# Prologue of layer 0 reworked: x tile loads spread among the adaLN weight loads, early w_in prefetch, and the first projection split by token group

A Trainium2 kernel in Tile, reviewed for correctness before it was run.

## The reference

~~~python
import math
import jax, jax.numpy as jnp
from jax import lax
import numpy as np
D_MODEL = 1024
BATCH = 1
SEQ = 128
DEPTH = 2
DEC_BATCH = 1
DEC_SEQ = 1024
PAST_LEN = 128
GRID_W = 64
BRANCH_W = 512
N_BRANCH = 3
SSM_P = 16
SSM_G = BRANCH_W // SSM_P
SSM_N = 64
N_DIR = 2
FOURIER_GROUPS = 4
FOURIER_C = BRANCH_W // FOURIER_GROUPS
HEAD_DIM = 64
N_HEADS = BRANCH_W // HEAD_DIM
N_KV = 2
KV_GROUP = N_HEADS // N_KV
KV_W = N_KV * HEAD_DIM
Q_BLOCK = 128
ROPE_THETA = 10000.0
EPS = 1e-6
DT_MIN = 1e-3
DT_MAX = 1e-1
SPLITS = (BRANCH_W, 2 * BRANCH_W, 3 * BRANCH_W, 4 * BRANCH_W, 5 * BRANCH_W,
          5 * BRANCH_W + KV_W, 5 * BRANCH_W + 2 * KV_W)
IN_WIDTH = 6 * BRANCH_W + 2 * KV_W
kernel_name = 'hybrid_s5_fnet_gqa_diffusion_step'
def rmsnorm(x, g):
    x32 = x.astype(jnp.float32)
    y = x32 * lax.rsqrt(jnp.mean(x32 * x32, axis=-1, keepdims=True) + EPS)
    return (y * g.astype(jnp.float32)).astype(x.dtype)
def adaln(cvec, w, b):
    m = jax.nn.silu(cvec) @ w + b
    shift, scale, gate = jnp.split(m[:, None, :], 3, axis=-1)
    return shift, scale, gate
def axial_rope(seq):
    rows = seq // GRID_W
    row = jnp.repeat(jnp.arange(rows), GRID_W).astype(jnp.float32)
    col = jnp.tile(jnp.arange(GRID_W), rows).astype(jnp.float32)
    n_freq = HEAD_DIM // 4
    inv = ROPE_THETA ** (-jnp.arange(n_freq, dtype=jnp.float32) / n_freq)
    ang = jnp.concatenate([row[:, None] * inv, col[:, None] * inv], axis=-1)
    return jnp.cos(ang), jnp.sin(ang)
def apply_rope(x, cos, sin):
    x32 = x.astype(jnp.float32)
    x1, x2 = x32[..., 0::2], x32[..., 1::2]
    c, s = cos[None, :, None, :], sin[None, :, None, :]
    out = jnp.stack([x1 * c - x2 * s, x1 * s + x2 * c], axis=-1)
    return out.reshape(x.shape).astype(x.dtype)
def blocked_attention(q, k, v):
    b, s = q.shape[0], q.shape[1]
    nblk = s // Q_BLOCK
    qb = q.reshape(b, nblk, Q_BLOCK, N_KV, KV_GROUP, HEAD_DIM).transpose(1, 0, 2, 3, 4, 5)
    scale = HEAD_DIM ** -0.5
    def one_block(qi):
        sc = jnp.einsum('bqkgd,bskd->bkgqs', qi, k).astype(jnp.float32) * scale
        p = jax.nn.softmax(sc, axis=-1).astype(v.dtype)
        return jnp.einsum('bkgqs,bskd->bqkgd', p, v)
    o = lax.map(one_block, qb)
    return o.transpose(1, 0, 2, 3, 4, 5).reshape(b, s, N_HEADS * HEAD_DIM)
def s5_discretise(a_re, a_im, log_dt, b_re, b_im):
    lam = lax.complex(a_re.astype(jnp.float32), a_im.astype(jnp.float32))
    dt = jnp.exp(log_dt.astype(jnp.float32))[:, None]
    a_bar = jnp.exp(lam * dt)
    b_mat = lax.complex(b_re.astype(jnp.float32), b_im.astype(jnp.float32))
    b_bar = ((a_bar - 1.0) / lam)[..., None] * b_mat
    return a_bar, b_bar
def s5_scan(u32, a_bar, b_bar, h0, reverse):
    bu = jnp.einsum('bsgp,gnp->bsgn', u32.astype(jnp.complex64), b_bar)
    if h0 is not None:
        first = -1 if reverse else 0
        bu = bu.at[:, first].add(a_bar * h0)
    a = jnp.broadcast_to(a_bar, bu.shape)
    def combine(e1, e2):
        a1, b1 = e1
        a2, b2 = e2
        return a1 * a2, a2 * b1 + b2
    _, hs = lax.associative_scan(combine, (a, bu), axis=1, reverse=reverse)
    return hs
def s5_mixer(u, a_re, a_im, log_dt, b_re, b_im, c_re, c_im, d_skip, h0_f, h0_b):
    b, s, _ = u.shape
    u32 = u.astype(jnp.float32).reshape(b, s, SSM_G, SSM_P)
    y = d_skip.astype(jnp.float32).reshape(SSM_G, SSM_P) * u32
    finals = []
    for d, (h0, rev) in enumerate(((h0_f, False), (h0_b, True))):
        a_bar, b_bar = s5_discretise(a_re[d], a_im[d], log_dt[d], b_re[d], b_im[d])
        hs = s5_scan(u32, a_bar, b_bar, h0, rev)
        c_mat = lax.complex(c_re[d].astype(jnp.float32), c_im[d].astype(jnp.float32))
        y = y + jnp.real(jnp.einsum('bsgn,gpn->bsgp', hs, c_mat))
        finals.append(hs[:, 0] if rev else hs[:, -1])
    return y.reshape(b, s, BRANCH_W).astype(u.dtype), finals
def fourier_mix(u):
    b, s, _ = u.shape
    u32 = u.astype(jnp.float32).reshape(b, s, FOURIER_GROUPS, FOURIER_C)
    z = jnp.real(jnp.fft.fft2(u32, axes=(1, 3), norm='ortho'))
    return z.reshape(b, s, BRANCH_W).astype(u.dtype)
def mixer_layer(x, cvec, lw, ctx_kv, ssm_h0, rope):
    (norm_g, ada_w, ada_b, w_in, a_re, a_im, log_dt, b_re, b_im, c_re, c_im, d_skip,
     glu_w, fnet_w, q_gain, k_gain, w_branch, merge_w, merge_b, w_out) = lw
    b, s, _ = x.shape
    shift, scale, gate = adaln(cvec, ada_w, ada_b)
    h = rmsnorm(x, norm_g) * (1.0 + scale) + shift
    a_in, a_gate, f_in, f_gate, q, k, v, c_gate = jnp.split(h @ w_in, SPLITS, axis=-1)
    h0_f, h0_b = (None, None) if ssm_h0 is None else ssm_h0
    ya, finals = s5_mixer(a_in, a_re, a_im, log_dt, b_re, b_im, c_re, c_im, d_skip, h0_f, h0_b)
    za = jax.nn.gelu(ya) @ glu_w
    ya = za[..., :BRANCH_W] * jax.nn.sigmoid(za[..., BRANCH_W:])
    yf = fourier_mix(f_in) @ fnet_w
    q = rmsnorm(q.reshape(b, s, N_HEADS, HEAD_DIM), q_gain)
    k = rmsnorm(k.reshape(b, s, N_KV, HEAD_DIM), k_gain)
    v = v.reshape(b, s, N_KV, HEAD_DIM)
    if rope is None:
        yc = blocked_attention(q, k, v)
    else:
        cos, sin = rope
        k_all = jnp.concatenate([apply_rope(k, cos, sin), ctx_kv[0]], axis=1)
        v_all = jnp.concatenate([v, ctx_kv[1]], axis=1)
        yc = blocked_attention(apply_rope(q, cos, sin), k_all, v_all)
    branches = jnp.stack([ya * jax.nn.silu(a_gate), yf * jax.nn.silu(f_gate),
                          yc * jax.nn.silu(c_gate)], axis=2)
    proj = jnp.einsum('bsnw,nwd->bsnd', branches, w_branch)
    g = jax.nn.sigmoid(h @ merge_w + merge_b).reshape(b, s, N_BRANCH, D_MODEL)
    merged = jnp.sum(g * proj, axis=2)
    return x + gate * (merged @ w_out), k, v, finals
def setup_inputs(seed: int = 0) -> dict:
    key = jax.random.key(seed)
    ks = jax.random.split(key, 32)
    f32 = jnp.float32
    def nrm(k, shape, scale):
        return jax.random.normal(k, shape, f32) * scale
    a_im = (math.pi * jnp.arange(SSM_N, dtype=f32))[None, None, None, :] + nrm(ks[12], (DEPTH, N_DIR, SSM_G, SSM_N), 0.01)
    return {
        'x_prompt': nrm(ks[0], (BATCH, SEQ, D_MODEL), 1.0),
        'x_sample': nrm(ks[1], (DEC_BATCH, DEC_SEQ, D_MODEL), 1.0),
        'cache_k': nrm(ks[2], (DEC_BATCH, DEPTH, PAST_LEN, N_KV, HEAD_DIM), 1.0),
        'cache_v': nrm(ks[3], (DEC_BATCH, DEPTH, PAST_LEN, N_KV, HEAD_DIM), 1.0),
        'state_ssm': nrm(ks[4], (DEC_BATCH, DEPTH, N_DIR, SSM_G, SSM_N, 2), 0.1),
        'c': nrm(ks[5], (DEC_BATCH, D_MODEL), 1.0),
        'c_ctx': nrm(ks[6], (D_MODEL,), 1.0),
        'norm_g': 1.0 + nrm(ks[7], (DEPTH, D_MODEL), 0.02),
        'ada_w': nrm(ks[8], (DEPTH, D_MODEL, 3 * D_MODEL), D_MODEL ** -0.5),
        'ada_b': nrm(ks[9], (DEPTH, 3 * D_MODEL), 0.02),
        'w_in': nrm(ks[10], (DEPTH, D_MODEL, IN_WIDTH), D_MODEL ** -0.5),
        'ssm_a_re': -0.5 + nrm(ks[11], (DEPTH, N_DIR, SSM_G, SSM_N), 0.01),
        'ssm_a_im': a_im,
        'ssm_log_dt': jax.random.uniform(ks[13], (DEPTH, N_DIR, SSM_G), f32, math.log(DT_MIN), math.log(DT_MAX)),
        'ssm_b_re': nrm(ks[14], (DEPTH, N_DIR, SSM_G, SSM_N, SSM_P), (2 * SSM_P) ** -0.5),
        'ssm_b_im': nrm(ks[15], (DEPTH, N_DIR, SSM_G, SSM_N, SSM_P), (2 * SSM_P) ** -0.5),
        'ssm_c_re': nrm(ks[16], (DEPTH, N_DIR, SSM_G, SSM_P, SSM_N), SSM_N ** -0.5),
        'ssm_c_im': nrm(ks[17], (DEPTH, N_DIR, SSM_G, SSM_P, SSM_N), SSM_N ** -0.5),
        'ssm_d': nrm(ks[18], (DEPTH, BRANCH_W), 1.0),
        'glu_w': nrm(ks[19], (DEPTH, BRANCH_W, 2 * BRANCH_W), BRANCH_W ** -0.5),
        'fnet_w': nrm(ks[20], (DEPTH, BRANCH_W, BRANCH_W), BRANCH_W ** -0.5),
        'q_gain': 1.0 + nrm(ks[21], (DEPTH, HEAD_DIM), 0.02),
        'k_gain': 1.0 + nrm(ks[22], (DEPTH, HEAD_DIM), 0.02),
        'w_branch': nrm(ks[23], (DEPTH, N_BRANCH, BRANCH_W, D_MODEL), BRANCH_W ** -0.5),
        'merge_w': nrm(ks[24], (DEPTH, D_MODEL, N_BRANCH * D_MODEL), D_MODEL ** -0.5),
        'merge_b': nrm(ks[25], (DEPTH, N_BRANCH * D_MODEL), 0.02),
        'w_out': nrm(ks[26], (DEPTH, D_MODEL, D_MODEL), D_MODEL ** -0.5),
        'final_g': 1.0 + nrm(ks[27], (D_MODEL,), 0.02),
    }
def reference(x_prompt, x_sample, cache_k, cache_v, state_ssm, c, c_ctx,
              norm_g, ada_w, ada_b, w_in, ssm_a_re, ssm_a_im, ssm_log_dt,
              ssm_b_re, ssm_b_im, ssm_c_re, ssm_c_im, ssm_d, glu_w, fnet_w,
              q_gain, k_gain, w_branch, merge_w, merge_b, w_out, final_g):
    rope = axial_rope(x_sample.shape[1])
    xp, xs = x_prompt, x_sample
    new_k, new_v, new_s = [], [], []
    for l in range(DEPTH):
        lw = (norm_g[l], ada_w[l], ada_b[l], w_in[l], ssm_a_re[l], ssm_a_im[l], ssm_log_dt[l],
              ssm_b_re[l], ssm_b_im[l], ssm_c_re[l], ssm_c_im[l], ssm_d[l], glu_w[l], fnet_w[l],
              q_gain[l], k_gain[l], w_branch[l], merge_w[l], merge_b[l], w_out[l])
        xp, k_l, v_l, fin = mixer_layer(xp, c_ctx[None, :], lw, None, None, None)
        new_k.append(k_l)
        new_v.append(v_l)
        new_s.append(jnp.stack([jnp.stack([jnp.real(hf), jnp.imag(hf)], axis=-1) for hf in fin], axis=1))
        st = state_ssm[:, l].astype(jnp.float32)
        h0 = lax.complex(st[..., 0], st[..., 1])
        xs, _, _, _ = mixer_layer(xs, c, lw, (cache_k[:, l], cache_v[:, l]), (h0[:, 0], h0[:, 1]), rope)
    y_prompt = rmsnorm(xp, final_g)
    y_sample = rmsnorm(xs, final_g)
    new_cache_k = jnp.stack(new_k, axis=1)
    new_cache_v = jnp.stack(new_v, axis=1)
    new_state_ssm = jnp.stack(new_s, axis=1)
    return (y_prompt, y_sample, new_cache_k, new_cache_v, new_state_ssm)
_drawn_inputs = setup_inputs
def setup_inputs(seed=0):
    import zlib
    import numpy as np
    out = dict(_drawn_inputs(seed))
    spreads = {}
    factors = {'cache_k': 8.0,
     'cache_v': 7.47,
     'state_ssm': 4.549,
     'norm_g': 3.037,
     'ssm_a_re': 4.04,
     'q_gain': 8.0,
     'k_gain': 3.278,
     'merge_b': 8.0,
     'final_g': 3.083}
    for name, (base, spread) in spreads.items():
        noise = np.random.default_rng([zlib.crc32(name.encode()), seed]).standard_normal(out[name].shape)
        drawn = base * np.exp(spread * noise) if base else spread * noise
        out[name] = __import__('jax').numpy.asarray(drawn.astype(out[name].dtype))
    for name, factor in factors.items():
        out[name] = (out[name] * factor).astype(out[name].dtype)
    return out
~~~

## The kernel before

This version passed the check below.

Parts that the change does not touch are left out, as marked.

~~~python
import math
from contextlib import ExitStack, contextmanager
import numpy as np
import concourse.bass as bass
import concourse.tile as tile
from concourse import mybir
F = mybir.dt.float32
R = mybir.dt.float32r
AF = mybir.ActivationFunctionType
OP = mybir.AluOpType
AX = mybir.AxisListType
PSUM = bass.MemoryType.PSUM
DRAM = bass.MemoryType.DRAM
D = 1024
DEPTH = 2
SP = 128
SL = 1024
NT = SP + SL
BW = 512
KD = D // 128
HD = 64
NH = 8
NG = 32
SP_P = 16
NSTATE = 64
EPS = 1e-6
TS = [(0, 384), (384, 384), (768, 384)]
C_AIN, C_AG, C_FIN, C_FG, C_Q, C_KV, C_CG = 0, 512, 1024, 1536, 2048, 2560, 2816
TWO_PI = 2.0 * math.pi
MAGIC = 12582912.0
# ... lines 31 to 35 left out
def shape_constants():
# ... lines 37 to 61 left out
    col = np.tile(np.arange(64), SL // 64).astype(np.float32)
# ... lines 63 to 73 left out
    k["sel"] = np.tile(np.eye(2, dtype=np.float32), (2, 1))
    return k
PACE = (1, 1)
HGB = 3
HELD = 2
NA = 1
QT = 20
def drive(*gens):
    live = [[0.0, g, float(t)] for g, t in gens]
    while live:
# ... lines 84 to 88 left out
class Program:
    def __init__(self, ctx, tc, I, O, dbg=None):
        self.ctx, self.tc, self.nc, self.I, self.O, self.dbg = ctx, tc, tc.nc, I, O, dbg or {}
        self.perm = ctx.enter_context(tc.tile_pool(name="perm", bufs=1))
        self.ps = ctx.enter_context(tc.tile_pool(name="ps", bufs=1, space=PSUM))
        self.dp = ctx.enter_context(tc.tile_pool(name="dr", bufs=1, space=DRAM))
        self.hh, self.hl = {}, {}
    def sb(self, tag, shape, dtype=F, bufs=1, pool=None):
        return (pool or self.perm).tile(shape, dtype, name=tag, tag=tag, bufs=bufs)
# ... lines 98 to 103 left out
    def pst(self, tag, shape=(128, 512), dtype=F):
        return self.ps.tile(list(shape), dtype, name=tag, tag=tag, bufs={"pd": 2, "pt": 2, "pv": 1, "pa": 1}[tag])
    def dma(self, out, in_):
        if in_.dtype == R:
            out, in_ = out.bitcast(F), in_.bitcast(F)
        return self.nc.sync.dma_start(out, in_)
    def debug(self, name, ap, sl=None):
        if name in self.dbg:
            o = self.dbg[name]
            self.dma(o if sl is None else o[sl], ap)
    def act(self, out, in_, func=AF.Copy, bias=None, scale=None, accum=None):
        kw = {}
        if bias is not None:
# ... lines 117 to 145 left out
    def setup(self):
# ... lines 147 to 153 left out
        for i in range(4):
            nc.vector.tensor_copy(self.fold[32 * i:32 * i + 32], self.ident[32 * i:32 * i + 32, 32 * i:32 * i + 32])
        self.fold4 = self.sb("fold4", [128, 2], pool=self.xp)
        nc.vector.tensor_reduce(self.fold4, self.ident.rearrange("p (q c) -> p c q", c=32)[:, 0:2], axis=AX.X, op=OP.add)
        self.half9 = self.sb("half", [128, 9])
# ... lines 159 to 162 left out
        for i, vs in enumerate(vecs):
            n = sum(k for _, _, k in vs)
            st = self.sb(f"fvst{i}", [n, 128], pool=self.xp)
            col = self.sb(f"fv{i}", [128, n])
            off = 0
            for nm, ap, k in vs:
                (pdma if i else self.dma)(st[off:off + k], ap.rearrange("l (k p) -> (l k) p" if len(ap.shape) == 2 else "(k p) -> k p", p=128))
                m = k // DEPTH
                for l in range(1 if len(ap.shape) == 1 else DEPTH):
                    self.fv[nm, l] = col[:, off + m * l:off + m * l + (m if len(ap.shape) == 2 else k)]
                off += k
            ps = self.pst("pv")
            self.tr(ps[:, :n], st)
            self.act(col, ps[:, :n])
            if i == 0:
                self.load_x(0, 3)
        self.mods = {}
        self.silp = self.sb("silp", [128, KD, 32], pool=self.xp)
        nc.gpsimd.memset(self.silp, 0.0)
        self.silc = self.sb("silc", [128, KD, 2])
        sc = self.silc
        self.act(sc[:, :, 0], self.fv["c_ctx", 0], AF.Silu)
        self.act(sc[:, :, 1], self.fv["c", 0], AF.Silu)
        nc.vector.tensor_copy(self.silp[:, :, 0:2], sc)
        self.hmb = []
        for l in range(DEPTH):
            t = self.sb(f"hmb{l}", [128, 24])
            nc.vector.tensor_scalar(t, self.fv["merge_b", l], 0.5, None, op0=OP.mult)
            self.hmb.append(t)
        self.dmask = self.sb("dmask", [128, 16])
        pdma(self.dmask, I["dmask"])
        self.identr = self.sb("identr", [128, 128], R)
        pdma(self.identr, I["ident"])
        self.xT_d = [self.dp.tile([D, NT], F, name=f"xTd{l}") for l in range(DEPTH)]
    def vec_cols(self, v):
        st = self.sb("fgst", [8, 128], pool=self.xp)
        self.dma(st, v.rearrange("(k p) -> k p", p=128))
        ps = self.pst("pv")
        self.tr(ps[:, :8], st)
        col = self.sb("fg", [128, 8], pool=self.xp)
        self.act(col, ps[:, :8])
        return col
    def wload(self, ap):
        nk = ap.shape[0] // 128
        st = self.sb("wst", [128, 4, 128], bufs=4)
        self.dma(st[:, :nk], ap.rearrange("(k p) n -> p k n", p=128))
        return st, nk
    def wsplit(self, st, nk):
# ... lines 211 to 215 left out
    def dense_start(self):
        self.blocks, self.units, self.uload, self.usplit, self.upos = [], [], {}, {}, 0
        self.nl = self.nsplit = 0
    def dense_add(self, blocks):
        for b in blocks:
            b["u"] = []
            for ap in b["w"]:
                b["u"].append(len(self.units))
                self.units.append(ap)
            self.blocks.append(b)
    def dense_ahead(self, u, la=3, sa=1):
        while self.nl < min(len(self.units), u + la + 1):
            self.uload[self.nl] = self.wload(self.units[self.nl])
            self.nl += 1
        while self.nsplit < min(len(self.units), u + sa + 1):
            self.usplit[self.nsplit] = self.wsplit(*self.uload.pop(self.nsplit))
            self.nsplit += 1
    def dense(self, n):
        for _ in range(n):
            b = self.blocks.pop(0)
            u0 = b["u"][0]
            nk = b["nk"]
            if b.get("pre"):
                b["pre"]()
            js = b.get("js", (0, 1, 2))
            for j in js:
                w = TS[j][1]
                ps = self.pst("pd")
# ... lines 244 to 251 left out
                b["evac"](j, ps[:, :w])
                if j == js[-1]:
                    for u in b["u"]:
                        self.usplit.pop(u)
                yield 4 * 3 * 163
    def ada_alloc(self, l):
        if l not in self.mods:
            mod = self.sb(f"mod{l}", [128, 24, 2])
            A = self.sb(f"modA{l}", [128, 8, 2])
            self.mods[l] = dict(mod=mod, A=A, B=mod[:, 0:8], G=mod[:, 16:24])
    def ada_load(self, l, pool, bufs, o, k):
        st = self.sb("aw", [128, 2, 512], bufs=bufs, pool=pool)
        self.dma(st, self.I["ada_w"][l, 256 * k:256 * k + 256, 512 * o:512 * o + 512].rearrange("(a p) n -> p a n", p=128))
        return st
    def ada_first_gen(self, l, pool, parts):
        self.ada_alloc(l)
        units = [(o, k) for o in parts for k in range(4)]
        bufs, ld = 7, {}
        def load(i):
            ld[i] = self.ada_load(l, pool, bufs, *units[i])
            if i % 4 == 3:
                for t in ((3,), (4, 5), (), (6, 7, 8))[i // 4]:
                    self.load_x(t, t + 1)
        for i in range(bufs):
            load(i)
        pa = self.ps.tile([128, 3, 512], F, name="pa", tag="pa", bufs=1)
        for i, (o, k) in enumerate(units):
            ps = pa[:, i // 4 % 3]
            st = ld.pop(i)
            for h in range(2):
                q = 2 * (k % 2) + h
                self.mm(ps[32 * q:32 * q + 32], self.silp[:, 2 * k + h], st[:, h], k < 2, k >= 2, tile_position=(0, 32 * q))
            if i + bufs < len(units):
                load(i + bufs)
            if k == 3:
                with self.tc.high_priority():
                    row = self.sb("adarow", [128, 512], bufs=1, pool=pool)
                    self.act(row, ps)
                    pc = self.pst("pv")
# ... lines 291 to 294 left out
    def ada_out(self, l, o, pc):
        mod, A = self.mods[l]["mod"], self.mods[l]["A"]
        s = slice(4 * o, 4 * o + 4)
        pcv = pc[:, :8].rearrange("p (m c) -> p m c", c=2)
        self.tt(mod[:, s], pcv, self.fv["ada_b", l][:, s][:, :, None].to_broadcast([128, 4, 2]), OP.add)
        if o in (2, 3):
            g = slice(4 * (o - 2), 4 * (o - 2) + 4)
            self.stt(A[:, g], mod[:, s], 1.0, self.fv["norm_g", l][:, g][:, :, None].to_broadcast([128, 4, 2]), OP.add, OP.mult)
    def ada_side_gen(self, l, pool, parts, bufs=3):
        self.ada_alloc(l)
        units = [(o, k) for o in parts for k in range(4)]
        ld = {}
        for i, (o, k) in enumerate(units):
            while len(ld) < min(bufs - 1, len(units) - i):
                u = i + len(ld)
                ld[u] = self.ada_load(l, pool, bufs, *units[u])
            st = ld.pop(i)
            if k == 0:
                acc = self.sb("aacc", [128, 2, 512], bufs=2, pool=pool)
# ... lines 314 to 332 left out
    def load_x(self, t0, t1):
        I = self.I
        if t0 == 0:
            self.xt3 = [self.sb(f"hl{j}", [128, KD, 384]).rearrange("p k n -> p (k n)").rearrange("p (t d) -> p t d", t=3) for j in range(3)]
            self.xtok = [self.xt3[t // 3][:, t % 3] for t in range(9)]
        for t in range(t0, t1):
            src = (I["x_prompt"][0] if t == 0 else I["x_sample"][0]).rearrange("(c s) d -> s c d", s=8)
            self.dma(self.xtok[t], src if t == 0 else src[t - 1])
    def x_gen(self, xT, ssq):
        scr = self.sb("hh2", [128, KD, 384]).rearrange("p k n -> p (k n)")
        for t in range(9):
# ... lines 344 to 361 left out
    def ssq_add(self, acc, j, k, x):
        if k == 0:
            self.act(acc[j], x, AF.Square)
        else:
            sq = self.sb("sq", [128, 384], bufs=2, pool=self.np_)
            self.act(sq, x, AF.Square)
            self.tt(acc[j], acc[j], sq, OP.add)
    def rstd_cols(self, ssq, n):
        ms = self.sb("ms", [128, 9], bufs=2)
        self.nc.vector.tensor_scalar(ms[:, :n], ssq, 1.0 / D, EPS, op0=OP.mult, op1=OP.add)
# ... lines 372 to 381 left out
    def rstd_of(self, acc, j):
# ... lines 383 to 385 left out
        return self.rstd_cols(ps[:, :3], 3)
    def h_tiles(self, js=(0, 1, 2)):
        for j in js:
            self.hh[j] = self.sb(f"hh{j}", [128, KD, 384], R)
            self.hl[j] = self.sb(f"hl{j}", [128, KD, 384], R)
    def h_unit(self, l, j, k, x, rb, tmp):
        A, B = self.mods[l]["A"], self.mods[l]["B"]
# ... lines 393 to 400 left out
    def xr_tile(self):
        return self.sb("xr", [128, 384], bufs=3, pool=self.np_)
    def h_gen(self, l, xT, acc, js):
        yield 4000
        for j in js:
# ... lines 406 to 409 left out
            for k in range(KD):
                self.h_unit(l, j, k, xT[:, k, 384 * j:384 * j + 384], rb, self.xr_tile())
                yield 900
    def rb_first(self, ssq, j):
        c = slice(3 * j, 3 * j + 3)
        self.tt(ssq[:, 0, c], ssq[:, 0, c], ssq[:, 1, c], OP.add)
        self.rb[j] = self.rstd_rows(self.rstd_cols(ssq[:, 0, c], 3), 3)
    def xr_first(self, xT, k):
        self.tt(self.xr0[:, k], xT[:, k, 0:384], self.rb[0], OP.mult)
    def h_first(self, xT, j, k):
        if j == 0:
            self.h_unit(0, j, k, self.xr0[:, k], None, self.xr_tile())
        else:
            self.h_unit(0, j, k, xT[:, k, 384 * j:384 * j + 384], self.rb[j], self.xr_tile())
    def rhs_h(self, k, j):
        return self.hh[j][:, k], self.hl[j][:, k]
    def colblk(self, w, c0, b, nk=8):
        return [w[512 * u:512 * u + 512, c0 + 128 * b:c0 + 128 * b + 128] for u in range(nk // 4)]
    def dma_rows(self, d, b, j, t, store):
# ... lines 429 to 435 left out
        for m, v in parts:
            self.dma(*((m, v) if store else (v, m)))
    def store_blocks(self, w, c0, nb, dst, func, rhs=None, nk=8):
        out = []
        for b in range(nb):
# ... lines 441 to 446 left out
    def ssm_setup_gen(self, l):
        nc, I, P = self.nc, self.I, self.gp
        V = nc.vector
        S = {}
# ... lines 451 to 571 left out
    def u_load(self, a_d, o):
        U = self.sb("ssU", [128, 8, 145], bufs=2, pool=self.gp)
# ... lines 574 to 585 left out
    def state_gen(self, l, a_d):
# ... lines 587 to 592 left out
        for i in range(8):
# ... lines 594 to 601 left out
            BA = self.sb("ss_BA", [128, 2, 4, 128], bufs=1, pool=self.gp)
# ... lines 603 to 608 left out
            U = Us[i // 2]
            for q in range(4):
                g = g0 + q
                ps = self.pst("pv") if q % 2 else self.ps.tile([128, 3, 512], F, name="pa", tag="pa", bufs=1)[:, 0]
# ... lines 613 to 621 left out
    def scan_gen(self, l):
        S, H = self.S, self.H
        for k in range(128):
            n = 2 if k < 16 else 1
            if n == 2:
                cur, nxt = H[:, :, :, k:k + 18:17], H[:, :, :, k + 1:k + 19:17]
                AR = S["AR"][:, :, :, None].to_broadcast([128, 2, 32, 2])
                AI = S["AI"][:, :, :, None].to_broadcast([128, 2, 32, 2])
            else:
                cur, nxt = H[:, :, :, k + 17:k + 18], H[:, :, :, k + 18:k + 19]
                AR, AI = S["AR"][:, :, :, None], S["AI"][:, :, :, None]
# ... lines 633 to 640 left out
    def finals(self, l):
        H = self.H
# ... lines 643 to 650 left out
    def ssm_out_gen(self, l, a_d, y_d):
        nc, S, H = self.nc, self.S, self.H
        tp_d = self.dp.tile([8, 128, 8, 128], F, name=f"tpd{l}")
        Er, Ei = S["EC"][:, 0], S["EC"][:, 1]
        Cr, Cn = S["Cre"], S["Cim"]
        CK = self.sb("ss_CK", [128, 2, 4, 15, 16], pool=self.gp)
# ... lines 657 to 660 left out
        def coef_gen(i):
# ... lines 662 to 664 left out
            CA = self.sb("ss_CA", [128, 2, 4, 16, 8], bufs=3, pool=self.gp)
# ... lines 666 to 677 left out
        def toeplitz(i):
# ... lines 679 to 685 left out
            KV = self.sb("ss_KV", [128, 240], bufs=2, pool=self.gp)
# ... lines 687 to 692 left out
            T = self.sb("ss_TP", [128, 4, 16, 8], bufs=2, pool=self.gp)
# ... lines 694 to 702 left out
        def out_gen(i):
# ... lines 704 to 706 left out
            Y = self.Ys
            for q in range(4):
# ... lines 709 to 711 left out
                if q % 2 == 0:
                    pp = self.pst("pv") if q else self.ps.tile([128, 3, 512], F, name="pa", tag="pa", bufs=1)[:, 0]
# ... lines 714 to 740 left out
    def qkv_tables(self, l):
# ... lines 742 to 746 left out
        CG = self.sb("qk_CG", [128, 2, 8, 64], pool=P)
        SG = self.sb("qk_SG", [128, 2, 8, 64], pool=P)
# ... lines 749 to 757 left out
    def qkv_gen(self, l, qs_d, k_d, v_d, halves):
# ... lines 759 to 761 left out
        for half in halves:
            W = [[self.sb(f"qkW{u}{p}", [128, 4, 384], R, pool=P) for p in range(2)] for u in range(2)]
# ... lines 764 to 794 left out
            def post2(t, ps, rs):
# ... lines 796 to 830 left out
                def tail():
                    if t % 3 == 0:
                        self.qpa = self.ps.tile([128, 3, 512], R, name="pa", tag="pa", bufs=1)
# ... lines 834 to 888 left out
    def k_split(self, k3, t, k_d):
        P = self.gp
# ... lines 891 to 914 left out
    def fnet_gen(self, l, f_d, zf):
        nc, P = self.nc, self.gp
        V = nc.vector
        def load(g):
            X = self.sb("fn_X", [128, NT], bufs=3, pool=P)
            self.dma(X, f_d[128 * g:128 * g + 128, :])
            return X
        def sums(X):
            EO = self.sb("fn_EO", [128, 1028], bufs=2, pool=P)
            E, O = EO[:, 0:514], EO[:, 514:1028]
# ... lines 925 to 933 left out
        def parities(E, O):
            GF = self.sb("fn_G", [128, 4, 256], bufs=2, pool=P)
# ... lines 936 to 951 left out
        for g in range(4):
            X, E, GF = nX, nE, nG
            if g < 3:
                nX = load(g + 1)
            AB = self.sb("fn_AB", [128, 2, 8, 128], R, bufs=1, pool=P)
# ... lines 957 to 973 left out
            pq = self.ps.tile([128, 3, 512], F, name="pa", tag="pa", bufs=1)
# ... lines 975 to 984 left out
            Z = self.sb("fn_X", [128, NT], bufs=3, pool=P)
            Q = self.sb("fn_Q", [128, 512], bufs=1, pool=P)
# ... lines 987 to 1015 left out
    def attn_gen(self, l, qs_d, k_d, v_d, sgc_d, zc_d):
        nc, G = self.nc, self.gp
        KV, Q, Y, PT = {}, {}, {}, {}
# ... lines 1019 to 1034 left out
        def scores(i):
            h, s = i
            K = KV["k", h // 4]
            ps = self.ps.tile([128, 3, 512], F, name="pa", tag="pa", bufs=1)
# ... lines 1039 to 1041 left out
            P = self.sb("at_P", [128, 1152], bufs=2, pool=G)
            self.softmax(ps[:, :, :384], 1152, P)
            return P
        def trans(i, P):
# ... lines 1046 to 1048 left out
            T = PT[h, s // 2]
# ... lines 1050 to 1055 left out
        def pvm(h, p):
            T = PT.pop((h, p))
# ... lines 1058 to 1065 left out
        def prompt():
# ... lines 1067 to 1077 left out
            ps = self.ps.tile([128, 3, 512], F, name="pa", tag="pa", bufs=1)
# ... lines 1079 to 1084 left out
            P = self.sb("at_P", [128, 1152], bufs=2, pool=G)
# ... lines 1086 to 1094 left out
            T = [self.sb(f"at_PT{a}", [128, 9, 256], R, pool=G).rearrange("p k n -> p (k n)") for a in range(2)]
# ... lines 1096 to 1149 left out
    def zload_gen(self, z_d, zf, dve=True, held=0):
        ld = []
        def split():
            j, b, t = ld.pop(0)
            s = slice(384 * j, 384 * j + 384)
            self.act(zf[:, 0, b, s], t)
            self.tt(zf[:, 1, b, s], t, zf[:, 0, b, s].bitcast(F), OP.subtract, e=None if dve else self.nc.gpsimd)
        for j in range(3):
            for b in range(4):
                t = self.sb(("jt", "jo")[b % 2], [128, 384], bufs=3)
                self.dma_rows(z_d, b, j, t, False)
                ld.append((j, b, t))
                if held == 0:
                    split()
                elif len(ld) == held:
                    yield 1
                    while ld:
# ... lines 1167 to 1171 left out
    def zload_landed(self, z_d, zf, tag):
        ts = []
        for j in range(3):
            for b in range(4):
                t = self.sb(tag, [128, 384], bufs=12, pool=self.gp)
                self.dma_rows(z_d, b, j, t, False)
                ts.append((j, b, t))
        for _ in range(3):
            yield 1
        for i, (j, b, t) in enumerate(ts):
            s = slice(384 * j, 384 * j + 384)
            self.act(zf[:, 0, b, s], t)
            self.tt(zf[:, 1, b, s], t, zf[:, 0, b, s].bitcast(F), OP.subtract)
# ... lines 1185 to 1187 left out
    def pool(self, attr, l, sfx=""):
        with self.tc.tile_pool(name=f"{attr}{sfx}{l}", bufs=1) as p:
            setattr(self, attr, p)
            yield
    def run_all(self, g):
        for _ in g:
            pass
    def some(self, g, n):
        for _ in range(n):
            yield next(g)
    def beside(self, a, b, n):
        for _ in a:
            yield from self.some(b, n)
        yield from b
    def run_some(self, g, n):
        for _ in range(n):
            next(g, None)
    def open_ssm(self, l):
        self.spool, self.epool = ExitStack(), ExitStack()
        self.spool.enter_context(self.pool("sp", l))
        self.epool.enter_context(self.pool("ep", l))
    def layer(self, l, cs):
        nc, I = self.nc, self.I
        w_in = I["w_in"][l]
        dt_ = lambda n, shape, ty=F: self.dp.tile(list(shape), ty, name=f"{n}{l}")
        f_d, za_d, zb_d, zc_d = (dt_(n, (512, NT)) for n in ("fd", "zad", "zbd", "zcd"))
        a_d, y_d = ((dt_(n + "p", (512, SP)), dt_(n + "l", (512, SL))) for n in ("ad", "yd"))
        sg_d = [dt_(f"sgd{i}_", (512, NT)) for i in range(3)]
        qs_d = dt_("qsd", (8, 128, NT), R)
        k_d = dt_("kd", (2, 2, 128, 1280), R)
        v_d = dt_("vd", (2, 128, 10, 128), R)
        t_d = [dt_(f"td{i}_", (D, NT)) for i in range(2)]
        self.dense_start()
        def zrhs(zf):
            return lambda k, j: (zf()[:, 0, k, 384 * j:384 * j + 384], zf()[:, 1, k, 384 * j:384 * j + 384])
        zt = {}
        def rows(d, b, j):
# ... lines 1225 to 1227 left out
        def glu_blocks():
            out = []
            for b in range(4):
# ... lines 1231 to 1234 left out
                def eva(j, ps, b=b, th=th):
                    sg = self.jt(rows(sg_d[0], b, j))
                    o = self.jo()
                    self.stt(o, th.pop(j), 1.0, ps, OP.add, OP.mult)
                    self.stt(o, o, 0.5, sg, OP.mult, OP.mult)
                    self.dma(rows(za_d, b, j), o)
                r = zrhs(lambda: zt["y"])
                out.append(dict(w=self.colblk(I["glu_w"][l], 512, b, 4), nk=4, rhs=r, evac=evb))
                out.append(dict(w=self.colblk(I["glu_w"][l], 0, b, 4), nk=4, rhs=r, evac=eva))
            return out
        def fw_blocks():
            out = []
            for b in range(4):
# ... lines 1248 to 1251 left out
                def ev(j, ps, b=b, sg=sg):
                    o = self.jo()
                    self.tt(o, ps, sg.pop(j), OP.mult)
                    self.dma(rows(zb_d, b, j), o)
                out.append(dict(w=self.colblk(I["fnet_w"][l], 0, b, 4), nk=4, rhs=zrhs(lambda: zt["f"]), evac=ev, pre=pre))
            return out
        def gate_block(n, b, th):
            def ev(j, ps):
# ... lines 1260 to 1263 left out
                else:
                    th[j] = t
            return dict(w=self.colblk(I["merge_w"][l], 1024 * n, b), nk=8, rhs=self.rhs_h, evac=ev)
        def proj_block(n, b, th, key):
            def ev(j, ps):
# ... lines 1269 to 1271 left out
                else:
                    t = self.jt(rows(th["d"], b, j)) if "d" in th else th.pop(j)
                pt = self.jt(rows(t_d[n - 1], b, j)) if n > 0 else None
                o = self.jo()
# ... lines 1276 to 1280 left out
                else:
                    self.act(self.mh[j][:, b], o, scale=0.5)
                    self.stt(self.ml[j][:, b], o, 0.5, self.mh[j][:, b].bitcast(F), OP.mult, OP.subtract)
            return dict(w=self.colblk(I["w_branch"][l, n], 0, b, 4), nk=4, rhs=zrhs(lambda: zt[key]), evac=ev)
        thc = [{} for _ in range(8)]
        tha = {"d": dt_("tha", (D, NT))}
        thb = {"d": dt_("thb", (D, NT))}
        G = self.mods[l]["G"]
        nx = {}
        def out_blocks(js):
            out = []
            for b in range(8):
                def ev(j, ps, b=b):
                    xo = nx["x"]
                    xi = self.jt(rows(self.xT_d[l], b, j))
                    for (o, w, c) in (((0, 128, 0), (128, 256, 1)) if j == 0 else ((0, 384, 1),)):
                        s = slice(384 * j + o, 384 * j + o + w)
                        self.stt(xo[:, b, s], ps[:, o:o + w], G[:, b, c:c + 1], xi[:, o:o + w], OP.mult, OP.add)
                    s = slice(384 * j, 384 * j + 384)
                    self.ssq_add(nx["acc"], j, b, xo[:, b, s])
                    if l + 1 == DEPTH:
                        self.act(xo[:, b, s], xo[:, b, s], AF.Identity, scale=self.fgain[:, b:b + 1])
                        if j == 2:
                            if b == 0:
                                pa = self.ps.tile([128, 3, 512], F, name="pa", tag="pa", bufs=1)
                                self.tail = [[pa[:, i]] for i in range(3)]
                            elif b == 4:
                                for i, tag in enumerate(("pt", "pt", "pv")):
                                    self.tail[i].append(self.pst(tag))
                            for i in range(3):
                                self.tr(self.tail[i][b // 4][:, 128 * (b % 4):128 * (b % 4) + 128], xo[:, b, 768 + 128 * i:896 + 128 * i])
                    if j == js[-1] and l + 1 < DEPTH:
                        s = slice(384 * js[0], 384 * j + 384)
                        self.dma(self.xT_d[l + 1][128 * b:128 * b + 128, s], xo[:, b, s])
                out.append(dict(w=self.colblk(I["w_out"][l], 0, b), nk=8, js=js,
                                rhs=lambda k, j: (self.mh[j][:, k], self.ml[j][:, k]), evac=ev))
            return out
        self.dense_add(self.store_blocks(w_in, C_AIN, 4, a_d, AF.Copy))
        self.dense_add(self.store_blocks(w_in, C_FIN, 4, f_d, AF.Copy))
        self.dense_add(self.store_blocks(w_in, C_AG, 4, sg_d[0], AF.Silu))
        self.dense_add(self.store_blocks(w_in, C_FG, 4, sg_d[1], AF.Silu))
        self.dense_add(self.store_blocks(w_in, C_CG, 4, sg_d[2], AF.Silu))
        self.dense_add([gate_block(0, b, tha) for b in range(8)])
        self.dense_add([gate_block(1, 0, thb)])
        self.dense_add(glu_blocks())
        self.dense_add([gate_block(1, b, thb) for b in range(1, 6)])
        self.dense_add(fw_blocks())
        self.dense_add([gate_block(1, 6, thb)])
        self.dense_add([proj_block(0, b, tha, "a") for b in range(8)])
        self.dense_add([gate_block(1, 7, thb)])
        self.dense_add([proj_block(1, b, thb, "b") for b in range(8)])
        self.dense_add([gate_block(2, b, thc[b]) for b in range(8)])
        self.dense_add([proj_block(2, b, thc[b], "c") for b in range(8)])
        self.dense_add(out_blocks((0, 1)))
        self.dense_add(out_blocks((2,)))
        run = self.run_all
        with self.spool:
            with self.epool:
                if l == 0:
                    with self.pool("gp", l, "s"):
                        drive((self.dense(4), 40), (self.ssm_setup_gen(l), 2))
                else:
                    run(self.dense(4))
                if l == 0:
                    for k in range(KD):
                        self.dma(self.xT_d[0][128 * k:128 * k + 128, :], self.xT0[:, k])
                with self.pool("gp", l, "m"):
                    drive((self.dense(4), 47), (self.state_gen(l, a_d), 29))
            with self.pool("qp", l):
                with self.pool("gp", l, "q"):
                    self.qkt = self.qkv_tables(l)
                    def qkv():
                        yield from self.qkv_gen(l, qs_d, k_d, v_d, (0,))
                        yield from self.qkv_gen(l, qs_d, k_d, v_d, (1,))
                    q = qkv()
                    self.run_some(q, 8)
                    drive((self.scan_gen(l), 103), (self.dense(12), 140))
                    drive((q, 78), (self.dense(2), 21))
                    self.finals(l)
                with self.pool("gp", l, "o"):
                    drive((self.dense(6), 12*6), (self.ssm_out_gen(l, a_d, y_d), 33), (self.qtail_gen(), QT))
        with self.pool("gp", l, "u"):
            zt["y"] = self.sb("A1", [128, 2, 4, NT], R)
            run(self.beside(self.zload_landed(y_d, zt["y"], "yl"), self.dense(1), 1))
            drive((self.dense(8), 47), (self.ada_side_gen(l, self.gp, (4, 5)), 6))
        with self.pool("gp", l, "f"):
            self.fnet_tables()
            zt["f"] = self.sb("A1", [128, 2, 4, NT], R)
            run(self.dense(1))
            drive((self.dense(3), 48), (self.fnet_gen(l, f_d, zt["f"]), 48))
        with self.pool("gp", l, "a"):
            def merges():
                yield from self.dense(5)
                zt["a"] = self.sb("A1", [128, 2, 4, NT], R)
                yield from self.beside(self.zload_gen(za_d, zt["a"], False, HELD), self.dense(1), NA)
                yield from self.dense(8)
                zt["b"] = self.sb("A1", [128, 2, 4, NT], R)
                yield from self.beside(self.zload_gen(zb_d, zt["b"], False, 2), self.dense(1), 1)
                yield from self.dense(8)
            m = merges()
            for k in self.attn_gen(l, qs_d, k_d, v_d, sg_d[2], zc_d):
                self.run_some(m, k)
            run(m)
        with self.pool("gp", l, "c"):
            zt["c"] = self.sb("A1", [128, 2, 4, NT], R)
            run(self.zload_gen(zc_d, zt["c"]))
            if l + 1 < DEPTH:
                run(self.dense(1))
                drive((self.dense(7), 41), (self.ada_side_gen(l + 1, self.gp, (2, 0, 3, 1)), 10))
            else:
                run(self.dense(8))
            self.h_tiles()
            self.mh, self.ml = dict(self.hh), dict(self.hl)
            run(self.dense(8))
        if l + 1 < DEPTH:
            self.open_ssm(l + 1)
        self.np_ = cs.enter_context(self.tc.tile_pool(name=f"np{l}", bufs=1))
        if l + 1 == DEPTH:
            self.xp = cs.enter_context(self.tc.tile_pool(name="xp2", bufs=1))
            self.fgain = self.vec_cols(I["final_g"])
        nx["x"] = self.sb("A1", [128, KD, NT])
        nx["acc"] = self.ssq_alloc()
        if l + 1 < DEPTH:
            with self.pool("gp", l + 1, "s"):
                drive((self.dense(8), 62), (self.ssm_setup_gen(l + 1), 2))
        else:
            run(self.dense(8))
        if l + 1 < DEPTH:
            side = self.h_gen(l + 1, nx["x"], nx["acc"], (0, 1))
        else:
            side = self.final_gen(nx["x"], nx["acc"], (0, 1))
        drive((self.dense(8), 31), (side, 20 if l + 1 < DEPTH else 35))
        for nm, dd in (("ad", a_d), ("yd", y_d), ("fd", f_d), ("zad", za_d), ("zbd", zb_d), ("zcd", zc_d), ("sgd0", sg_d[0]), ("td1", t_d[1])):
            if isinstance(dd, tuple):
                self.debug(f"{nm}{l}", dd[0], (slice(None), slice(0, SP)))
                self.debug(f"{nm}{l}", dd[1], (slice(None), slice(SP, NT)))
            else:
                self.debug(f"{nm}{l}", dd)
        return nx["x"], nx["acc"]
    def final_gen(self, xT, acc, js):
        nc = self.nc
        yp = self.O[0][0].rearrange("(c s) d -> s c d", s=8)
        ys = self.O[1][0].rearrange("(c s) d -> s c d", s=8)
        for j in js:
            ps = self.pst("pd" if j == 2 else "pv")
            for i in range(3):
# ... lines 1427 to 1429 left out
            for i in range(3):
                yo = self.sb("yo", [128, D], bufs=3, pool=self.xp)
                t = 3 * j + i
                for h in range(2):
                    c = slice(512 * h, 512 * h + 512)
                    if j == 2:
                        pt = self.tail[i][h]
                    else:
                        pt = self.pst("pt")
                        for k in range(4):
                            self.tr(pt[:, 128 * k:128 * k + 128], xT[:, 4 * h + k, 128 * t:128 * t + 128])
                    if h == 0:
                        self.act(yo[:, c], pt, AF.Identity, scale=r[:, i:i + 1])
                    else:
                        nc.vector.tensor_scalar(yo[:, c], pt, r[:, i:i + 1], None, op0=OP.mult)
                    self.dma((yp if t == 0 else ys[t - 1])[..., c], yo[:, c])
                    yield 4 * 109
    def run(self):
        self.open_ssm(0)
        with ExitStack() as cs:
            self.np_ = cs.enter_context(self.tc.tile_pool(name="np", bufs=1))
            self.xp = cs.enter_context(self.tc.tile_pool(name="xp", bufs=1))
            self.setup()
            self.xT0 = xT = self.sb("A1", [128, KD, NT])
            ssq = self.sb("ssqt", [128, 2, 9], pool=self.xp)
            self.rb = {}
            self.xr0 = self.sb("xr0", [128, KD, 384], pool=self.xp)
            ada = self.ada_first_gen(0, self.xp, (2, 0, 3, 1))
            xg = self.x_gen(xT, ssq)
            self.run_some(xg, 6)
            self.h_tiles((0,))
            self.rb_first(ssq, 0)
            for k in range(KD):
                self.xr_first(xT, k)
            next(ada)
            self.run_some(xg, 2)
            next(ada)
            self.run_some(xg, 4)
            self.h_tiles((1,))
            self.rb_first(ssq, 1)
            for k in range(4):
                self.h_first(xT, 0, k)
            next(ada)
            for k in range(2):
                self.h_first(xT, 1, k)
            next(ada)
            with self.tc.high_priority():
                for k in range(4, 8):
                    self.h_first(xT, 0, k)
            self.run_all(ada)
            for k in range(2, 5):
                self.h_first(xT, 1, k)
            self.run_all(xg)
            self.h_tiles((2,))
            self.rb_first(ssq, 2)
            for k in range(5, 8):
                self.h_first(xT, 1, k)
            for k in range(KD):
                self.h_first(xT, 2, k)
        for l in range(DEPTH):
            for j in range(3):
                self.debug(f"hh{l}", self.hh[j].bitcast(F), (slice(None), slice(None), slice(384 * j, 384 * j + 384)))
            with ExitStack() as cs:
                xT, acc = self.layer(l, cs)
                if l + 1 < DEPTH:
                    self.run_all(self.h_gen(l + 1, xT, acc, (2,)))
                else:
                    self.run_all(self.final_gen(xT, acc, (2,)))
_INS = ["x_prompt", "x_sample", "cache_k", "cache_v", "state_ssm", "c", "c_ctx", "norm_g", "ada_w", "ada_b", "w_in",
        "ssm_a_re", "ssm_a_im", "ssm_log_dt", "ssm_b_re", "ssm_b_im", "ssm_c_re", "ssm_c_im", "ssm_d", "glu_w", "fnet_w",
        "q_gain", "k_gain", "w_branch", "merge_w", "merge_b", "w_out", "final_g"]
_OUTS = [(1, 128, 1024), (1, 1024, 1024), (1, 2, 128, 2, 64), (1, 2, 128, 2, 64), (1, 2, 2, 32, 64, 2)]
def kernel(**inputs):
    import concourse.bacc as bacc
    from concourse.bass_utils import run_bass_kernel_spmd
    nc = bacc.Bacc("TRN2", target_bir_lowering=False, num_devices=1)
    arrays, I = {}, {}
    named = [(n, np.ascontiguousarray(inputs[n])) for n in _INS]
    named += [("k_" + n, np.ascontiguousarray(a, np.float32)) for n, a in shape_constants().items()]
    for n, a in named:
        arrays[f"in_{n}_dram"] = a
        I[n.removeprefix("k_") if n.startswith("k_") and n not in _INS else n] = nc.dram_tensor(
            f"in_{n}_dram", a.shape, mybir.dt.from_np(a.dtype), kind="ExternalInput").ap()
    O = [nc.dram_tensor(f"out_{i}_dram", s, F, kind="ExternalOutput").ap() for i, s in enumerate(_OUTS)]
    with tile.TileContext(nc) as tc, ExitStack() as ctx:
        Program(ctx, tc, I, O).run()
    r = run_bass_kernel_spmd(nc, [arrays], core_ids=[0])
    return tuple(r.results[0][f"out_{i}_dram"] for i in range(len(_OUTS)))
~~~

## The change

The change aims to start the first w_in projection sooner. Token group 0 is normalised first and its four a_in blocks run with `js=(0,)`, while a new `later()` generator prepares groups 1 and 2 alongside. The x tile DMAs are interleaved with the adaLN weight DMAs so that the queue serves the earliest consumers first, and the first four w_in units are prefetched into the `wst` slots. The setup pools stay open until `later()` has finished, and are then closed before the SSM setup pool opens.

~~~diff
--- before.py
+++ after.py
@@ -174,9 +174,9 @@
             ps = self.pst("pv")
             self.tr(ps[:, :n], st)
             self.act(col, ps[:, :n])
             if i == 0:
-                self.load_x(0, 3)
+                self.load_x(0, 1)
         self.mods = {}
         self.silp = self.sb("silp", [128, KD, 32], pool=self.xp)
         nc.gpsimd.memset(self.silp, 0.0)
         self.silc = self.sb("silc", [128, KD, 2])
@@ -268,11 +268,17 @@
         units = [(o, k) for o in parts for k in range(4)]
         bufs, ld = 7, {}
         def load(i):
             ld[i] = self.ada_load(l, pool, bufs, *units[i])
-            if i % 4 == 3:
-                for t in ((3,), (4, 5), (), (6, 7, 8))[i // 4]:
+            t = {0: 1, 1: 2, 9: 3, 11: 4, 13: 5}.get(i)
+            if t:
+                self.load_x(t, t + 1)
+            if i == 15:
+                w = [ap for b in range(2) for ap in self.colblk(self.I["w_in"][l], C_AIN, b)]
+                for t in range(6, 9):
+                    self.prew.append(self.wload(w.pop(0)))
                     self.load_x(t, t + 1)
+                self.prew.append(self.wload(w.pop(0)))
         for i in range(bufs):
             load(i)
         pa = self.ps.tile([128, 3, 512], F, name="pa", tag="pa", bufs=1)
         for i, (o, k) in enumerate(units):
@@ -1205,8 +1211,18 @@
     def open_ssm(self, l):
         self.spool, self.epool = ExitStack(), ExitStack()
         self.spool.enter_context(self.pool("sp", l))
         self.epool.enter_context(self.pool("ep", l))
+    def later(self):
+        for j in (1, 2):
+            for _ in range(3):
+                self.run_some(self.xg, 2)
+                yield 1100
+            self.h_tiles((j,))
+            self.rb_first(self.ssq, j)
+            for k in range(KD):
+                self.h_first(self.xT0, j, k)
+                yield 600
     def layer(self, l, cs):
         nc, I = self.nc, self.I
         w_in = I["w_in"][l]
         dt_ = lambda n, shape, ty=F: self.dp.tile(list(shape), ty, name=f"{n}{l}")
@@ -1314,9 +1330,13 @@
                         self.dma(self.xT_d[l + 1][128 * b:128 * b + 128, s], xo[:, b, s])
                 out.append(dict(w=self.colblk(I["w_out"][l], 0, b), nk=8, js=js,
                                 rhs=lambda k, j: (self.mh[j][:, k], self.ml[j][:, k]), evac=ev))
             return out
-        self.dense_add(self.store_blocks(w_in, C_AIN, 4, a_d, AF.Copy))
+        if l == 0:
+            self.dense_add([dict(b, js=(0,)) for b in self.store_blocks(w_in, C_AIN, 4, a_d, AF.Copy)])
+            self.uload = dict(enumerate(self.prew))
+            self.nl = len(self.prew)
+        self.dense_add([dict(b, js=(1, 2)) if l == 0 else b for b in self.store_blocks(w_in, C_AIN, 4, a_d, AF.Copy)])
         self.dense_add(self.store_blocks(w_in, C_FIN, 4, f_d, AF.Copy))
         self.dense_add(self.store_blocks(w_in, C_AG, 4, sg_d[0], AF.Silu))
         self.dense_add(self.store_blocks(w_in, C_FG, 4, sg_d[1], AF.Silu))
         self.dense_add(self.store_blocks(w_in, C_CG, 4, sg_d[2], AF.Silu))
@@ -1333,13 +1353,16 @@
         self.dense_add([proj_block(2, b, thc[b], "c") for b in range(8)])
         self.dense_add(out_blocks((0, 1)))
         self.dense_add(out_blocks((2,)))
         run = self.run_all
+        if l == 0:
+            drive((self.dense(4), 1), (self.later(), 1))
+            self.cs0.close()
         with self.spool:
             with self.epool:
                 if l == 0:
                     with self.pool("gp", l, "s"):
-                        drive((self.dense(4), 40), (self.ssm_setup_gen(l), 2))
+                        drive((self.dense(4), 40), (self.ssm_setup_gen(l), 3))
                 else:
                     run(self.dense(4))
                 if l == 0:
                     for k in range(KD):
@@ -1445,51 +1468,34 @@
                     self.dma((yp if t == 0 else ys[t - 1])[..., c], yo[:, c])
                     yield 4 * 109
     def run(self):
         self.open_ssm(0)
-        with ExitStack() as cs:
-            self.np_ = cs.enter_context(self.tc.tile_pool(name="np", bufs=1))
-            self.xp = cs.enter_context(self.tc.tile_pool(name="xp", bufs=1))
-            self.setup()
-            self.xT0 = xT = self.sb("A1", [128, KD, NT])
-            ssq = self.sb("ssqt", [128, 2, 9], pool=self.xp)
-            self.rb = {}
-            self.xr0 = self.sb("xr0", [128, KD, 384], pool=self.xp)
-            ada = self.ada_first_gen(0, self.xp, (2, 0, 3, 1))
-            xg = self.x_gen(xT, ssq)
-            self.run_some(xg, 6)
-            self.h_tiles((0,))
-            self.rb_first(ssq, 0)
-            for k in range(KD):
-                self.xr_first(xT, k)
-            next(ada)
-            self.run_some(xg, 2)
-            next(ada)
-            self.run_some(xg, 4)
-            self.h_tiles((1,))
-            self.rb_first(ssq, 1)
-            for k in range(4):
-                self.h_first(xT, 0, k)
-            next(ada)
-            for k in range(2):
-                self.h_first(xT, 1, k)
-            next(ada)
-            with self.tc.high_priority():
-                for k in range(4, 8):
-                    self.h_first(xT, 0, k)
-            self.run_all(ada)
-            for k in range(2, 5):
-                self.h_first(xT, 1, k)
-            self.run_all(xg)
-            self.h_tiles((2,))
-            self.rb_first(ssq, 2)
-            for k in range(5, 8):
-                self.h_first(xT, 1, k)
-            for k in range(KD):
-                self.h_first(xT, 2, k)
+        cs = self.cs0 = ExitStack()
+        self.np_ = cs.enter_context(self.tc.tile_pool(name="np", bufs=1))
+        self.xp = cs.enter_context(self.tc.tile_pool(name="xp", bufs=1))
+        self.prew = []
+        self.setup()
+        self.xT0 = xT = self.sb("A1", [128, KD, NT])
+        ssq = self.ssq = self.sb("ssqt", [128, 2, 9], pool=self.xp)
+        self.rb = {}
+        self.xr0 = self.sb("xr0", [128, KD, 384], pool=self.xp)
+        ada = self.ada_first_gen(0, self.xp, (2, 0, 3, 1))
+        xg = self.xg = self.x_gen(xT, ssq)
+        self.run_some(xg, 6)
+        self.h_tiles((0,))
+        self.rb_first(ssq, 0)
+        for k in range(KD):
+            self.xr_first(xT, k)
+        next(ada)
+        next(ada)
+        for k in range(4):
+            self.h_first(xT, 0, k)
+        next(ada)
+        next(ada)
+        for k in range(4, 8):
+            self.h_first(xT, 0, k)
+        self.run_all(ada)
         for l in range(DEPTH):
-            for j in range(3):
-                self.debug(f"hh{l}", self.hh[j].bitcast(F), (slice(None), slice(None), slice(384 * j, 384 * j + 384)))
             with ExitStack() as cs:
                 xT, acc = self.layer(l, cs)
                 if l + 1 < DEPTH:
                     self.run_all(self.h_gen(l + 1, xT, acc, (2,)))
~~~

## The check

The check is the build for the chip, then a run in the instruction-level simulator with its race detector on. The run must end, and the outputs must be finite and agree with the reference within bounds. The ways it can end:

A. it passes
B. a data race: two accesses to the same memory (SBUF, PSUM or DRAM) that nothing orders, a PSUM bank conflict among them
C. a semaphore race: a wait that different increments can meet, or an increment or clear that is not ordered with a wait and can change what the wait sees
D. deadlock or hang: instructions wait on each other for ever, whether the build finds the cycle, the simulator stops, or the run times out
E. NaN or inf turns up in an output or on the way
F. wrong values: finite, but they differ from the reference by more than the check allows
G. a read of memory that was never written or still holds another tile's data, or an access out of bounds
H. the build refuses the kernel: no space, an operand or instruction that the hardware rules do not allow, or a check of the builder such as low-precision accumulation
I. the chip stops the program with an error

## The review, before the run

**Order of x loads against their readers (highest risk).** The old `setup` issued `self.load_x(0, 3)`, so tiles 0, 1 and 2 were written before anything read them. The new one issues `self.load_x(0, 1)`, which writes tile 0 only.

Tiles 1 and 2 now come from `t = {0: 1, 1: 2, 9: 3, 11: 4, 13: 5}.get(i)` inside `load(i)`, a closure in `ada_first_gen`. That function is driven by `next(ada)`, so it is a generator. The line `ada = self.ada_first_gen(0, self.xp, (2, 0, 3, 1))` runs none of its body, and `load(0)` and `load(1)` execute only at the first `next(ada)`.

The new `run` keeps this sequence: `xg = self.xg = self.x_gen(xT, ssq)`, `self.run_some(xg, 6)`, `self.h_tiles((0,))`, `self.rb_first(ssq, 0)`, eight `xr_first` calls, and only then `next(ada)`.

The body of `x_gen` is hidden, but its pace can be derived. `rb_first(ssq, 0)` reads columns 0 to 2 of `ssq`, and `xr_first` reads `xT[:, k, 0:384]`, which is three 128-token tiles. The old code added 2 and then 4 steps before `rb_first(ssq, 1)`. That is two steps per tile, so six steps consume `xtok[0]`, `xtok[1]` and `xtok[2]`.

The reads of `xtok[1]` and `xtok[2]` are therefore traced before any write to those slices. Tile derives dependencies from traced order, so the later DMAs become write-after-read successors and cannot feed these reads. The parent tile `hl0` already has its slot from the write of tile 0. Its other two thirds are fresh bytes in `perm`, the first pool opened, and this is the tag's first use. They are unwritten memory, which the simulator fills with NaN. If it does not stop at the read itself, NaN enters `ssq`, `rb[0]`, `xT` and group 0.

**Remaining x tiles.** With `bufs = 7`, the first `next(ada)` loads units 0 to 10 and so x tile 3. The second loads units 11 to 14 and so x tiles 4 and 5. The third loads unit 15 and so x tiles 6 to 8. All of these precede `later()`, so groups 1 and 2 are ordered correctly.

**adaLN halves.** Parts 2 and 0 are done after two `next(ada)` calls, before `h_first` for k 0 to 3. Parts 3 and 1 are done after four, before k 4 to 7. Safe.

**Prefetched weights.** `prew` holds four loads, and `wst` has `bufs=4`. The order, block 0 then block 1 with two units each, matches units 0 to 3. `self.nl` is set to 4 after `dense_start` has cleared `uload`. At u=0, `dense_ahead` wants `nl` to be 4, so it loads nothing twice. Safe.

**Split blocks.** The first four blocks run j=0 and the next four run j=1 and 2 with reloaded weights. Together they cover every row of `a_d` once. The release test `j == js[-1]` handles both tuples. Safe.

**`hl1`, `hl2`, `hh2` reuse.** `later()` runs six `x_gen` steps before each `h_tiles((j,))`. The x tiles in `hl{j}` are read before the new tile is written, and the last use of scratch `hh2` precedes its replacement. Safe.

**Pools.** `np` and `xp` sit above `sp` and `ep`. No pool opens between them and `self.cs0.close()`, which unwinds in reverse order before `gp` opens. `xr` and `rb` are last needed in `later()`. The nesting matches the earlier setup phase, so peak space should not rise.

**PSUM.** Dense work takes and evacuates `pd`. The adaLN work on `pa` ends before `later()` starts. Nothing new holds a bank across a cycle.

The place that deserves the least trust is `self.run_some(xg, 6)` ahead of the first `next(ada)`. The expected first failure is a read of never-written SBUF. The same fault could instead be reported as NaN.

A 3%, B 1%, C 1%, D 3%, E 25%, F 2%, G 62%, H 3%, I 0%

Forecast: G

## The result

The version read memory that it had not written, or went out of bounds.

~~~text
RuntimeError: Attempt to read data for sbuf tensor hl0_95 (id: 13) accessed memory that's uninitialized
~~~

## The repair

A later version passed the same check. Against the failing version:

~~~diff
--- before.py
+++ after.py
@@ -274,18 +274,19 @@
                 self.load_x(t, t + 1)
             if i == 15:
                 w = [ap for b in range(2) for ap in self.colblk(self.I["w_in"][l], C_AIN, b)]
                 for t in range(6, 9):
                     self.prew.append(self.wload(w.pop(0)))
                     self.load_x(t, t + 1)
                 self.prew.append(self.wload(w.pop(0)))
         for i in range(bufs):
             load(i)
+        yield None
         pa = self.ps.tile([128, 3, 512], F, name="pa", tag="pa", bufs=1)
         for i, (o, k) in enumerate(units):
             ps = pa[:, i // 4 % 3]
             st = ld.pop(i)
             for h in range(2):
                 q = 2 * (k % 2) + h
                 self.mm(ps[32 * q:32 * q + 32], self.silp[:, 2 * k + h], st[:, h], k < 2, k >= 2, tile_position=(0, 32 * q))
             if i + bufs < len(units):
                 load(i + bufs)
@@ -1474,18 +1475,19 @@
         self.xp = cs.enter_context(self.tc.tile_pool(name="xp", bufs=1))
         self.prew = []
         self.setup()
         self.xT0 = xT = self.sb("A1", [128, KD, NT])
         ssq = self.ssq = self.sb("ssqt", [128, 2, 9], pool=self.xp)
         self.rb = {}
         self.xr0 = self.sb("xr0", [128, KD, 384], pool=self.xp)
         ada = self.ada_first_gen(0, self.xp, (2, 0, 3, 1))
         xg = self.xg = self.x_gen(xT, ssq)
+        next(ada)
         self.run_some(xg, 6)
         self.h_tiles((0,))
         self.rb_first(ssq, 0)
         for k in range(KD):
             self.xr_first(xT, k)
         next(ada)
         next(ada)
         for k in range(4):
             self.h_first(xT, 0, k)
~~~

## Which parts matter

Each of these was run through the same check:

- only the part of the repair at lines 283 to 283 (from `pa = self.ps.tile([128, 3, 512], F, name="pa", tag="pa", bufs=1)`) of the failing version: read memory that it had not written, or went out of bounds, as before
- only the part of the repair at lines 1483 to 1483 (from `self.run_some(xg, 6)`) of the failing version: was refused by the build ("StopIteration:  /   line 1522, in kernel: Program(ctx, tc, I, O).run() /   line 1494, in run: next(ada)")

## Why

The fault is in the order in which `run` traces its generators. `setup` now ends its x loading with `self.load_x(0, 1)`, so only x tile 0 has been written when it returns. `load_x` places `xtok[t]` at `self.xt3[t // 3][:, t % 3]`. Tiles 0, 1 and 2 are therefore the three thirds of one `hl0` buffer, and two of those thirds are still blank.

Their loads have moved into `load(i)` of `ada_first_gen`: `t = {0: 1, 1: 2, 9: 3, 11: 4, 13: 5}.get(i)`. Unit 0 brings x tile 1 and unit 1 brings x tile 2. `ada_first_gen` is a generator, so `ada = self.ada_first_gen(0, self.xp, (2, 0, 3, 1))` executes none of this. The loop `for i in range(bufs): load(i)` first runs at the first `next(ada)`.

In the failing `run`, `self.run_some(xg, 6)` comes before that call. The earlier version advanced `xg` by six steps before `rb_first(ssq, 0)` and by 2 + 4 before `rb_first(ssq, 1)`. Each `rb_first` covers three tiles, which makes two steps per tile. Six steps therefore consume tiles 0, 1 and 2, and the reads of tiles 1 and 2 are traced while no write to them exists.

Tile orders accesses as they are traced, so it places the late DMAs after those reads. The simulator then stops with "Attempt to read data for sbuf tensor hl0_95 (id: 13) accessed memory that's uninitialized". The buffer it names is the one that holds tiles 0 to 2.

The repair has two lines. `yield None` after the initial loads makes a stopping point at which units 0 to 6, and with them x tiles 1 and 2, have been issued but none of the generator's matmuls has been traced. The new `next(ada)` before `self.run_some(xg, 6)` runs the generator to that point. Every read of tiles 1 and 2 now has a preceding write to depend on. This cures the fault and keeps the interleaving of x loads with adaLN loads.

The runs of parts show that both lines are needed. With the `yield` alone, the first `next(ada)` still follows the reads, and the same kind of failure returns.

With the extra `next(ada)` alone, `run` makes five calls. The build stopped with StopIteration at line 1494, which counts out as the fifth call. The failing generator therefore has four yields, which the original four calls used up. That run ended during the build, so it does not show whether the read would have been satisfied.

The rest of the change is not at fault. The prefetched units in `prew`, the split `js=(0,)` and `js=(1, 2)` blocks, `later()`, the longer life of the `np` and `xp` pools and the new `drive` weights are the same in the version that passed.

The message does not say which engine read first or whether the bytes were in tile 1 or tile 2. Most of the body of `x_gen` is among the lines left out, so the two steps per tile are inferred from the call counts. Restoring `self.load_x(0, 3)` and dropping the entries `0: 1, 1: 2` should also remove the fault, at the cost of the new load order; not run.

## On a chip

It would do harm on a chip as well: by the code, nothing loads tiles 1 and 2 before they are read, so the parts of `rb[0]`, group 0's `h` and the residual in `xT0` that belong to tiles 1 and 2 would be built from whatever bytes those thirds of `hl0` held, and the later DMAs would arrive too late to help. This rests on the code; no chip run is shown, and what those bytes would hold is not known.

## The review in hindsight

The review was right in cause and letter. The deciding step was to treat `ada` as a generator and ask when its body first runs: "runs none of its body, and `load(0)` and `load(1)` execute only at the first `next(ada)`". It set that against `self.run_some(xg, 6)`, with two steps per tile worked out from the old 6 and 2 + 4 counts, since most of the body of `x_gen` was not printed.

It also narrowed how the tool would see it, with NaN left open as the second possibility. Tile 0's write had already given `hl0` its slot, and this was the tag's first use in `perm`, the first pool opened, so the missing bytes were unwritten memory, not a stale tile or a wait that could never be met. The place it trusted least is where the repair puts its new `next(ada)`. The items it marked safe hold in the version that passed, where each adaLN part finishes one `next(ada)` call later in the count but in the same order against the `h_first` calls. No real flaw shows.

## What to carry to other kernels

When a load moves into a Python generator, find the `next` call that first executes it and compare that with the first traced read. Creating the generator issues nothing, and Tile does not move a write ahead of a read of the same bytes that was traced before it. When a stopping point or a `next` call is added to cure this, count yields against calls: here each half of the repair failed without the other.
